# A change to a kernel

A Trainium2 kernel in raw Bass. Each change is traced through the code before it is run; then its result is given, and at the end why.

## The inputs

From the reference program:

~~~python
D_MODEL = 1024
BATCH = 1
SEQ = 256
DEPTH = 1
N_META = 16
POOL_WINDOWS = (2, 4, 8, 16)
N_POOL_GROUPS = 4
POOL_WIDTH = D_MODEL
POOL_GROUP_DIM = POOL_WIDTH // N_POOL_GROUPS
DN_HEADS = 8
DN_HEAD_DIM = 128
DN_WIDTH = DN_HEADS * DN_HEAD_DIM
CONV_WIDTH = 4
CHUNK = 64
N_EXPERT_GROUPS = 4
EXPERTS_PER_GROUP = 8
N_EXPERTS = N_EXPERT_GROUPS * EXPERTS_PER_GROUP
TOP_K_IN_GROUP = 2
D_FF_EXPERT = 512
NORM_EPS = 1e-6
PROJ_SPLITS = [POOL_WIDTH, POOL_WIDTH + 3 * DN_WIDTH, POOL_WIDTH + 4 * DN_WIDTH,
               POOL_WIDTH + 4 * DN_WIDTH + DN_HEADS, POOL_WIDTH + 4 * DN_WIDTH + 2 * DN_HEADS,
               POOL_WIDTH + 4 * DN_WIDTH + 2 * DN_HEADS + D_MODEL]
PROJ_COLS = POOL_WIDTH + 4 * DN_WIDTH + 2 * DN_HEADS + 2 * D_MODEL
kernel_name = "hybrid_pool_gdn_hiermoe_block"
~~~

The reference program's inputs, by name, type and shape:

~~~text
x: float32 [1, 256, 1024]
meta_tokens: float32 [16, 1024]
norm_mix_w: float32 [1, 1024]
w_in: float32 [1, 1024, 7184]
conv_w: float32 [1, 4, 3072]
pool_w: float32 [1, 4, 256, 256]
pool_scale: float32 [1, 1024]
a_log: float32 [1, 8]
dt_bias: float32 [1, 8]
dn_norm_w: float32 [1, 128]
w_out: float32 [1, 1024, 1024]
norm_ffn_w: float32 [1, 1024]
router_group_w: float32 [1, 1024, 4]
router_group_b: float32 [1, 4]
router_expert_w: float32 [1, 1024, 32]
router_expert_b: float32 [1, 32]
expert_w_gate: float32 [1, 4, 8, 1024, 512]
expert_w_up: float32 [1, 4, 8, 1024, 512]
expert_w_down: float32 [1, 4, 8, 512, 1024]
norm_final_w: float32 [1024]
~~~

## The kernel

This version passes the check below. Parts that the changes do not touch are left out, as marked.

~~~python
from contextlib import ExitStack
import numpy as np
import concourse.bass as bass
from concourse import mybir
F32 = mybir.dt.float32
F32R = mybir.dt.float32r
I32 = mybir.dt.int32
U32 = mybir.dt.uint32
ALU = mybir.AluOpType
ACT = mybir.ActivationFunctionType
AX = mybir.AxisListType
P = 128
D = 1024
KT = D // P
META = 16
SEQ = 256
TT = SEQ // P
# ... lines 18 to 31 left out
EXPERTS = GROUPS * PER_GROUP
FF = 512
# ... lines 34 to 39 left out
CHUNK = 4096
SLOTS = 64
# ... lines 42 to 44 left out
RINGS = 3
PAIRS = EXPERTS // 2
QUADS = EXPERTS // 4
PARTS = 4
ROOMS = 2
WIDE = 4 * SLOTS
LOOK = EXPERTS - 8
EARLY = [(1, 0), (1, 1), (1, 2)]
RING_AT = [0, 1, 8, 2, 6, 7, 3, 4, 5]
# ... lines 54 to 62 stand in the diff
ROW_CONV, ROW_MIX, ROW_POOL, ROW_DN, ROWS = 0, 96, 104, 112, 113
FIRST_PIECE = 13
PIECE_STEP = 3
# ... lines 66 to 71 left out
POOL_PARTS = 4
# ... lines 73 to 90 left out
def plan():
    ops, order_of = {}, []
    def op(key, eng, took, deps, due, gets=None, frees=(), table=None, land=0.0):
# ... lines 94 to 269 left out
    def give(key):
# ... lines 271 to 337 left out
SEQ_OF, WHERE, USES, _, _, _ = plan()
# ... lines 339 to 347 left out
def build_block(nc, x, meta_tokens, norm_mix_w, w_in, conv_w, pool_w, pool_scale, a_log, dt_bias, dn_norm_w,
# ... lines 349 to 351 left out
    with ctx:
# ... lines 353 to 363 left out
        S = Named()
        with nc.sbuf_tensor("ring", [P, 9, CHUNK], F32) as ring:
# ... lines 366 to 372 left out
        def take(n, rows=P):
# ... lines 374 to 376 left out
        def take_hall(n, rows=P):
# ... lines 378 to 394 left out
        def chunks(n, rows=CH):
# ... lines 396 to 408 left out
        def aliased(name, shape, dt=F32):
            with nc.sbuf_tensor(name, shape, dt) as t:
# ... lines 411 to 420 left out
        give = sb("give", [P, TT * P], F32R)
        give2 = sb("give2", [P, TT * P], F32R)
        gives = (give, give2)
        desk_at = [0]
        def lay(shape, rows=P):
# ... lines 426 to 444 left out
        spare = sb("spare", [P, CHUNK // 2])
        poolw = spare[:, 0:D].rearrange("p (g a c) -> p g a c", g=2, a=2)
        merged = aliased("merged", [P, KT, SEQ])
        ysb = aliased("ysb", [P, D])
        ylo = sb("ylo", [P, D], F32R)
        yhi = sb("yhi", [P, D], F32R)
        x0 = aliased("x0", [P, TT, D])
        xhi = sb("xhi", [P, TT, D], F32R)
        mhi = xhi[:].rearrange("p i d -> p (i d)")
# ... lines 454 to 460 stand in the diff
        eps = sb("eps", [P, 1])
        prm = take_hall(P)
        prmT = sb("prmT", [P, ROWS])
# ... lines 464 to 476 left out
        def plane(i, rows=CH, n=24):
            return small[0:rows, i, 0:n]
        def plane3(i, rows=CH):
            return (norms[0:rows, i - 32, :] if i >= 32 else small[0:rows, i, 0:24]).rearrange("p (c h) -> p c h", c=NC_)
        X_, AX_, E_, LN_, RL_, SP_, G_, EB_, BETA_, NBETA_, GAM_, EGAM_, CD_, KD_, GL_, SKB_ = range(16)
        MS_, RS_, OSS_, ORS_ = 16, 17, 18, 20
        RKK_, RK_, NB2_, SK2_, QE_ = 32, 33, 34, 35, 36
        banks = ctx.enter_context(nc.psum_tensor("banks", [P, 8, 512], F32))
        pb = [banks[:, i, :] for i in range(8)]
# ... lines 486 to 489 left out
        def lay_bench(shape):
            n = int(np.prod(shape))
            desk_at[0] += n
            assert desk_at[0] <= bench.shape[1], desk_at[0]
            v = bench[:, desk_at[0] - n:desk_at[0]]
            names = "abcd"[:len(shape)]
            return v if len(shape) == 1 else v.rearrange(f"p ({' '.join(names)}) -> p {' '.join(names)}", **dict(zip(names[1:], shape[1:])))
        Gd = spare[0:CH, D:D + LP].rearrange("p (c t) -> p c t", c=NC_)
        xgT = lay_bench([ROOMS, KT, WIDE])
# ... lines 499 to 509 stand in the diff
            return 4 + n % 3
        routw = spare[:, 0:KT * 36].rearrange("p (k n) -> p k n", k=KT)
        rbias = sb("rbias", [P, 36])
        before, every = give[:, 0:P], give[:, P:2 * P]
        ticks = sb("ticks", [P, TT, EXPERTS], F32R)[:]
        rs = sb("rs", [P, TT, 24])
        ru = sb("ru", [P, TT, 16], U32)
        iota_e = sb("iota_e", [P, EXPERTS])
# ... lines 518 to 524 stand in the diff
        gate_v = expert_w_gate[0].rearrange("g e (p k) f -> (g e) p (k f)", p=P)
        up_v = expert_w_up[0].rearrange("g e (p k) f -> (g e) p (k f)", p=P)
        down_v = expert_w_down[0].rearrange("g e (p j) d -> (g e) p (j d)", p=P)
        def filled(eng, key):
            b, n = WHERE[key]
            eng.wait_ge(full[b], n + 1)
            return pb[b]
        def taken(eng, key):
            b, n = WHERE[key]
            eng.wait_ge(free[b], n + 1)
# ... lines 535 to 547 left out
        def low_made(eng, n):
            name, count = LO_AT[n]
            eng.wait_ge(S(name), count)
# ... lines 551 to 557 left out
        def spread(mask, n=CH):
            return mask.rearrange("p (o t) -> p o t", o=1).to_broadcast([CH, NC_, n])
# ... lines 560 to 570 stand in the diff
            eng.wait_ge(S("most"), 1)
            return eng.value_load(mosti[0:1, 0:1], min_val=0, max_val=SEQ)
        def overflow(eng, count, one_pass, rest):
            with eng.If(count <= SLOTS):
                rest(False)
            with eng.Else():
                with eng.Fori(1, PASSES) as ps:
# ... lines 578 to 581 left out
        def _(sp):
# ... lines 583 to 607 left out
            for step in SEQ_OF["sp"]:
                if step[0] == "land" and WIN_SLOTS <= step[1] < len(TILES):
                    n = step[1]
                    load_tile(n)
                    if n in PIECE_AT:
                        c, part = PIECE_AT[n]
                        rows = slice(32 * part, 32 * part + 32)
                        sp.dma_start(ring[rows, RING_AT[c], :], (gate_v, up_v, down_v)[c][0][rows]).then_inc(S(f"first_land{c}"), 16)
# ... lines 616 to 636 left out
            def one_pass(ps):
                base = EXPERTS * ps
                again = not isinstance(ps, int)
                def load(e, c):
                    if e >= RINGS:
                        sp.wait_ge(S(("gu", "gu", "y")[c]), base + (e - RINGS + 1))
                    elif again:
                        sp.wait_ge(S(("gu", "gu", "y")[c]), base)
# ... lines 645 to 651 stand in the diff
                            load(e, c)
# ... lines 653 to 664 stand in the diff
                with sp.Fori(1, PASSES) as ps:
                    one_pass(ps)
# ... lines 667 to 672 left out
        def _(act):
            for i in range(TT):
                act.dma_start(x0[64:128, i, :], x[0, i * P + 64:(i + 1) * P, :]).then_inc(S(f"x_land{i}"), 16)
            def warm(f, n):
                act.wait_ge(S("consts"), CONSTS["eps"])
                nc.scalar.activation(small[:, MS_, 8 + n:9 + n], eps[:], f).then_inc(S("warm"), 1)
            warm(ACT.Sqrt, 0)
            junk = merged[:].rearrange("p k t -> p (k t)")[:, 0:D]
            for n, i in enumerate((2, 0, 1)):
# ... lines 682 to 688 left out
                nc.scalar.activation(small[0:rows, MS_, 4 + i:5 + i], small[0:rows, MS_, i:i + 1], ACT.Sqrt, bias=eps[0:rows]).then_inc(S("rms"), 1)
            def round_tile(n):
# ... lines 691 to 695 left out
                nc.scalar.activation(whi[:, n % HI_SLOTS], win[:, n % WIN_SLOTS].rearrange("p k c -> p (k c)"), ACT.Copy).then_inc(S("whi"), 1)
            def take_tile(n, t, j):
                p = filled(act, ("proj", n))
                if t in "kqv":
# ... lines 700 to 704 left out
                    nc.scalar.activation(acc[:, i, FROM[t]:L], p[:, 0:L - FROM[t]], ACT.Copy, scale=w3).then_inc(S("tap3"), 1)
# ... lines 706 to 724 left out
            for step in SEQ_OF["act"]:
                kind = step[0]
                if kind == "uhi":
# ... lines 728 to 731 left out
                    nc.scalar.activation(uhi[:, k, :], pb[k][:, 0:L], ACT.Copy, scale=prmT[:, ROW_MIX + k:ROW_MIX + k + 1]).then_inc(S("uhi"), 1)
# ... lines 733 to 735 left out
                if kind == "abT":
                    p = filled(act, ("abp",))
                    act.wait_ge(S("consts"), CONSTS["abz"])
                    takes(nc.scalar.activation(abT[:, PAD:LP], p[0:16, 0:L], ACT.Copy), ("abp",))
                if kind == "axp":
                    act.wait_ge(S("xa"), 1)
                    nc.scalar.activation(plane(AX_), plane(X_), ACT.Abs).then_inc(S("a_chain"), 1)
                    act.wait_ge(S("a_chain"), 1)
                    nc.scalar.activation(plane(E_), plane(AX_), ACT.Exp, scale=-1.0).then_inc(S("a_chain"), 1)
                    p = filled(act, ("abt",))
# ... lines 746 to 752 stand in the diff
                    nc.scalar.activation(plane(KD_), plane(GL_), ACT.Exp).then_inc(S("egam"), 1)
                    p = filled(act, ("gamp",))
                    takes(nc.scalar.activation(plane(CD_, P), p[:, 32:56], ACT.Exp), ("gamp",))
# ... lines 756 to 759 left out
                if kind == "mixhi":
                    k = step[1]
                    act.wait_ge(S("mixed"), k + 1)
                    nc.scalar.activation(mhi[:, k * SEQ:(k + 1) * SEQ], merged[:, k, :], ACT.Copy).then_inc(S("mixhi"), 1)
# ... lines 764 to 769 left out
                if kind == "silu":
# ... lines 771 to 777 left out
                    nc.scalar.activation(kqv[:, h % KQV, i, PAD + FROM[t]:LP], acc[:, i, FROM[t]:L], ACT.Silu).then_inc(S("silu"), 1)
# ... lines 779 to 784 left out
                if kind == "rk":
                    h = step[1]
                    act.wait_ge(S("rkk"), h + 1)
                    nc.scalar.activation(plane3(RK_)[:, :, h:h + 1], plane3(RKK_)[:, :, h:h + 1], ACT.Sqrt).then_inc(S("rk"), 1)
                if kind == "ac":
# ... lines 790 to 794 left out
                    for r in range(3):
                        rows = slice(32 * r, 32 * r + 32)
                        nc.scalar.activation(Ac[rows, h % 2], Ab[rows, h % 2, :, rows], ACT.Copy).then_inc(S("ac"), 1)
# ... lines 798 to 832 left out
                        nc.scalar.activation(o1s[:, 0, :], osb[:, c, :], ACT.Square, scale=float(P) ** -0.5,
                                             accum_out=small[0:CH, OSS_, c:c + 1]).then_inc(S("oss"), 1)
# ... lines 835 to 841 stand in the diff
            warm(ACT.Sqrt, 2)
            act.wait_ge(S("gain_land"), 16)
            def cast(n):
                k, i = n % KT, n // KT
                act.wait_ge(S("turned"), KT + n + 1)
                nc.scalar.activation(x2T[:, k, i * P:(i + 1) * P], pb[turn_bank(n)][:, 0:P], ACT.Copy, scale=gain[:, k:k + 1]).then_inc(S("uT"), 1)
# ... lines 848 to 852 left out
            def root_mean(i):
                act.wait_ge(S("ms"), 3 + i + 1)
                nc.scalar.activation(rs[:, i, 22:23], rs[:, i, 0:1], ACT.Sqrt, bias=eps[:]).then_inc(S("rms"), 1)
# ... lines 856 to 865 left out
            for i in range(TT):
                act.wait_ge(S("rinv"), i + 1)
                nc.scalar.activation(xhi[:, i, :], xn[:, i, :], ACT.Copy, scale=rs[:, i, 1:2]).then_inc(S("xhi"), 1)
            act.wait_ge(S("logits"), TT)
            nc.scalar.activation(kept[:, D:2 * D], xres[:, 1, :], ACT.Copy).then_inc(S("kept"), 1)
# ... lines 871 to 877 left out
            for i in range(TT):
                act.wait_ge(S("rexp_in"), i + 1)
                nc.scalar.activation(rs[:, i, 8:12], rt[:, i, 1, 0:GROUPS], ACT.Exp, bias=rs[:, i, 2:3],
                                     accum_out=rs[:, i, 3:4]).then_inc(S("rexp"), 1)
                nc.scalar.activation(rs[:, i, 4:5], rs[:, i, 5:6], ACT.Exp).then_inc(S("rexp"), 1)
            def one_pass(ps):
                base = EXPERTS * ps
                again = not isinstance(ps, int)
# ... lines 886 to 929 stand in the diff
                    n = 2 * i + half
                    act.wait_ge(S("experts_done") if over else S("closed"), 1 if over else n + 1)
                    if n:
                        act.wait_ge(S("ms_last"), n)
                    nc.scalar.activation(junk3, pb[n][:], ACT.Square, scale=1.0 / 32.0, accum_out=rs[:, i, 12 + half:13 + half]).then_inc(S("ms_last"), 1)
                def root(i):
                    act.wait_ge(S("ms_sum"), i + 1)
                    nc.scalar.activation(rs[:, i, 15:16], rs[:, i, 14:15], ACT.Sqrt, bias=eps[:]).then_inc(S("rms_last"), 1)
# ... lines 938 to 945 left out
                nc.scalar.activation(xn[:, 1, 0:512], xn[:, 1, 0:512], ACT.Copy, scale=rs[:, 1, 21:22]).then_inc(S("final_side"), 1)
# ... lines 947 to 952 left out
        def _(pool):
# ... lines 954 to 962 left out
            pool.sem_inc(S("consts"), 1)
# ... lines 964 to 987 left out
            def low_tile(n):
                pool.wait_ge(S("whi"), n + 1)
                w = win[:, n % WIN_SLOTS].rearrange("p k c -> p (k c)")
                for part in range(POOL_PARTS):
                    cols = slice(part * D // POOL_PARTS, (part + 1) * D // POOL_PARTS)
# ... lines 993 to 1080 left out
        def _(dve):
# ... lines 1082 to 1088 left out
            for n, i in enumerate((2, 0, 1)):
# ... lines 1090 to 1093 left out
                for half in range(2):
                    cols = slice(half * 512, half * 512 + 512)
# ... lines 1096 to 1109 left out
            for step in SEQ_OF["dve"]:
# ... lines 1111 to 1116 left out
                if kind == "xa":
                    p = filled(dve, ("abt",))
                    dve.wait_ge(S("bias_land"), 2 * 16)
                    V.tensor_tensor(plane3(X_), p[0:CH, 0:48].rearrange("p (c n) -> p c n", c=3)[:, :, 0:8], bc8[:, 1:2, :].to_broadcast([CH, 3, 8]),
                                    ALU.add).then_inc(S("xa"), 1)
                    dve.wait_ge(S("xa"), 1)
                if kind == "beta":
                    taken(dve, ("abt",))
                    chain(V.tensor_scalar(plane(BETA_), plane(EB_), 1.0, None, ALU.add))
                    chain(V.reciprocal(plane(BETA_), plane(BETA_)))
# ... lines 1127 to 1133 stand in the diff
                if kind == "kdarg":
                    p = filled(dve, ("gamp",))
                    chain(V.tensor_copy(plane(GAM_), p[0:CH, 0:24]))
                    V.tensor_tensor(plane(GL_), p[0:CH, 32:56], plane(GAM_), ALU.subtract).then_inc(S("kdarg"), 1)
# ... lines 1138 to 1142 left out
                if kind == "taps":
# ... lines 1144 to 1150 left out
                    for tap in (2, 1, 0):
# ... lines 1152 to 1157 left out
                        else:
                            ins.then_inc(S("conv"), 1)
                            dve.wait_ge(S("conv"), 3 * j + i + 1)
                            dve.sem_inc(free[WHERE[("proj", n)][0]], 1)
                if kind == "zg":
# ... lines 1163 to 1165 left out
                    V.scalar_tensor_tensor(zs[:, j % 2, :], thB[:, :], 1.0, zs[:, j % 2, :], ALU.add, ALU.mult).then_inc(S("zg"), 1)
                if kind == "norm":
                    h = step[1]
                    p = filled(dve, ("nn", h))
                    def cols(i):
                        return plane3(i)[:, :, h:h + 1]
                    takes(V.tensor_scalar(sums[:, NC_:2 * NC_], p[0:CH, 0:NC_], EPS, None, ALU.add), ("nn", h))
                    g = filled(dve, ("G", h))
                    chain(V.tensor_tensor(Gd, c3(g[0:CH, 0:LP]), ident[0:CH, 0:CH].rearrange("p (o t) -> p o t", o=1).to_broadcast([CH, NC_, CH]), ALU.mult))
                    chain(V.tensor_reduce(sums[:, 0:NC_], Gd, AX.X, ALU.add))
                    chain(V.tensor_scalar(sums[:, 0:NC_], sums[:, 0:NC_], EPS, None, ALU.add))
                    taken(dve, ("nn", h))
# ... lines 1178 to 1186 stand in the diff
                    if h:
                        dve.wait_ge(S("darg"), 2 * h)
                    takes(V.tensor_tensor(rel[:], c3(p[0:CH, 0:LP]), per_token(GAM_, h, CH), ALU.subtract), ("gam", h))
# ... lines 1190 to 1201 left out
                if kind == "base":
# ... lines 1203 to 1209 left out
                    chain(V.tensor_tensor(Tc[:, h % 2], Tmp[:, 0], unit.rearrange("p (o t) -> p o t", o=1).to_broadcast([CH, NC_, 32]), ALU.add))
                    V.transpose(out=Uc[:, h % 2], in_=Tc[:, h % 2]).then_inc(S("base"), 1)
                if kind == "kb":
# ... lines 1213 to 1219 stand in the diff
                    h = step[1]
                    dve.wait_ge(S("kb"), h + 1)
                    if h == 0:
# ... lines 1223 to 1227 left out
                    takes(V.tensor_tensor(Kd[:, h % 3], c3(p[0:CH, 0:NC_ * P]), per_token(KD_, h, P), ALU.mult), ("KT", h))
# ... lines 1229 to 1366 left out
                V.tensor_tensor(plan[:, :, i], pb[4 + 2 * i][:, 64 * i:64 * i + EXPERTS], ticks[:, i, :].bitcast(F32), ALU.mult).then_inc(S("plan"), 1)
# ... lines 1368 to 1398 left out
            def one_pass(ps):
                again = not isinstance(ps, int)
                experts, pairs, parts = EXPERTS * ps, PAIRS * ps, QUADS * PARTS * ps
                def slots_of(q):
                    dve.wait_ge(S("gathered"), parts + q * PARTS)
# ... lines 1404 to 1408 left out
                def bring(q, part):
                    n = q * PARTS + part
                    dve.wait_ge(S("gathered"), parts + (n + 1))
                    if part == 0 and (again or q >= ROOMS):
                        dve.wait_ge(S("gu"), experts + (4 * q - 4))
                    per = KT // PARTS
                    gains = gain[:, per * part:per * (part + 1)].rearrange("p (k o) -> p k o", o=1)
                    V.tensor_tensor(xgT[:, q % ROOMS, per * part:per * (part + 1), :],
                                    pb[FIRST_BANK[part] if q == 0 and not again else 4][:].rearrange("p (k s) -> p k s", k=per),
                                    gains.to_broadcast([P, per, WIDE]), ALU.mult).then_inc(S("xgT"), 1)
                def lower(i):
                    for half in range(2):
                        cols = slice(half * 512, (half + 1) * 512)
# ... lines 1422 to 1427 stand in the diff
                    dve.wait_ge(S("fewer"), TT * ps)
                if again:
                    slots_of(0)
                    for part in range(PARTS):
# ... lines 1432 to 1440 left out
                for e in range(EXPERTS):
                    q, j, i, g = e // 4, e % 4, e // 2, e % 2
                    if g == 0 and i >= 2:
# ... lines 1444 to 1479 stand in the diff
                    cols = slice(half * 512, (half + 1) * 512)
                    dve.wait_ge(S("ms_last"), 2 * i + half + 1)
                    V.tensor_tensor(xn[:, i, cols], pb[2 * i + half][:], wfin[:, cols], ALU.mult).then_inc(S("gained"), 1)
                def total(i):
                    dve.wait_ge(S("ms_last"), 2 * i + 2)
                    V.tensor_tensor(rs[:, i, 14:15], rs[:, i, 12:13], rs[:, i, 13:14], ALU.add).then_inc(S("ms_sum"), 1)
# ... lines 1486 to 1506 left out
        def _(pe):
# ... lines 1508 to 1511 left out
            pe.wait_ge(S("consts"), CONSTS["ident"])
# ... lines 1513 to 1529 left out
            def parts(o, hi, lo, k, lo_at):
# ... lines 1531 to 1726 left out
            def logit(n):
# ... lines 1728 to 1730 left out
                ins = T.matmul(pb[7][:, 0:36], x2T[:, k, i * P:(i + 1) * P], routw[:, k, :], start=(k == 0), stop=(k == KT - 1),
                               skip_group_check=True)
# ... lines 1733 to 1765 left out
            def one_pass(ps):
                again = not isinstance(ps, int)
                experts, pairs, parts = EXPERTS * ps, PAIRS * ps, QUADS * PARTS * ps
                def gather(q, part, k):
                    n = q * PARTS + part
                    per = KT // PARTS
                    if k == 0:
                        pe.wait_ge(S("hot"), QUADS * ps + q + 2)
                        pe.wait_ge(S("xgT"), parts + n - 2)
# ... lines 1775 to 1782 left out
                def gather_first():
# ... lines 1784 to 1801 left out
                    for t in range(TT):
                        products(xhi, PARTS - 1, t)
                    for t in range(TT):
                        pe.wait_ge(S("xlo"), TT + t + 1)
# ... lines 1806 to 1817 stand in the diff
                    if not first:
# ... lines 1819 to 1834 stand in the diff
                    ins.then_inc(S("gu"), 1)
                def spread(i):
                    pe.wait_ge(S("give"), pairs + (i + 1))
                    for half in range(2):
                        pe.wait_ge(S("ylo"), 2 * (PAIRS - 1) * ps + (2 * i + half + 1))
                        for t in range(TT):
                            for y in (yhi, ylo):
# ... lines 1842 to 1871 stand in the diff
                def down(e):
                    pe.wait_ge(S("hT"), experts + (e + 1))
                    if e == 0 and not again:
# ... lines 1875 to 1888 stand in the diff
                    q, j = e // 4, e % 4
                    if q + 1 < QUADS:
                        for k in range(KT // PARTS):
                            gather(q + 1, j, k)
                if again:
                    for part in range(PARTS):
                        for k in range(KT // PARTS):
# ... lines 1896 to 1908 stand in the diff
                        if not again:
                            for n in SEEDS_AT.get(e, ()):
# ... lines 1911 to 1926 stand in the diff
                if over:
                    pe.sem_inc(S("experts_done"), 1)
# ... lines 1929 to 1953 left out
~~~

## The check

Each version is built for the chip and then run in the instruction-level simulator with its race detector on. The run must end, and the outputs must be finite and agree with the reference within bounds. A version can fail by a data race, a semaphore race, a deadlock, NaN or inf, wrong values, a read of memory that it has not written, or a refusal by the build. The simulator fills memory that was never written with NaN and refuses most reads of bytes that still belong to an earlier tile.

## Change 1, to the kernel above

~~~diff
--- before.py
+++ after.py
@@ -54,9 +54,11 @@
 CAST_ACT = [0, 1, 2, 3, 4, 10, 11, 12, 13, 14, 15]
 SEEDS_AT = {0: [2], 1: [3]}
 FIRST_BANK = [5, 4, 7, 6]
-YS = 2 * EXPERTS - 1
+YS = 2 * EXPERTS - 2
+GIVES = PAIRS + 1
 LAG = 2
-SHORT = (EXPERTS - 1) % RINGS
+HTS = LAG + 2
+PIECES = {(EXPERTS - 1, 1): 4, (EXPERTS - 1, 2): 4, (EXPERTS - 2, 2): 2}
 WARM = 16
 BRIDGE = 4
 KQV = 4
@@ -454,7 +456,8 @@
         def mixed_low(k):
             return (ylo, yhi)[k // 4][:, k % 4 * SEQ:(k % 4 + 1) * SEQ]
         wfin = spare[:, 0:D]
-        ylast = ring[:, RING_AT[3 * ((EXPERTS - 2) % RINGS)], 0:D]
+        closing_ring = ring[:, RING_AT[3 * ((EXPERTS - 2) % RINGS)], 0:D]
+        ylasts = closing_ring[:, 0:512], closing_ring[:, 512:D]
         gain = sb("gain", [P, KT])
         ident = sb("ident", [P, P])
         ones = sb("ones", [P, P])
@@ -499,11 +502,13 @@
         rt = bench[:, KT * WIDE:KT * WIDE + TT * 18 * 32].rearrange("p (a b c) -> p a b c", a=TT, b=18)
         xres = bench[:, 0:TT * D].rearrange("p (i d) -> p i d", i=TT)
         junk2 = bench[:, KT * WIDE + TT * 18 * 32:KT * WIDE + TT * 18 * 32 + D]
-        hmid = lay_bench([FF])[0:SLOTS]
+        hmid_all = lay_bench([FF])
+        hmid = hmid_all[0:SLOTS]
         hotw = lay_bench([TT, 2, SLOTS])
         plan = lay_bench([EXPERTS, 2 * TT])
         wslot = lay_bench([2])
-        hT = spare[:, D:D + (LAG + 1) * 4 * SLOTS].rearrange("p (n j s) -> p n j s", n=LAG + 1, j=4)
+        hmid_last = hmid_all[:, 0:FF // 2].rearrange("p (j c) -> p j c", j=2)
+        hT = spare[:, D:D + HTS * 4 * SLOTS].rearrange("p (n j s) -> p n j s", n=HTS, j=4)
         x2T = merged
         kept = merged[:].rearrange("p k t -> p (k t)")
         def turn_bank(n):
@@ -518,7 +523,7 @@
         iota_g = sb("iota_g", [P, EXPERTS])
         iota_c = sb("iota_c", [P, SLOTS])
         below = sb("below", [P, P])
-        share = xgT[:, 0, 0, :]
+        shares = xgT[:, 0, 0, :], xgT[:, 0, 1, :]
         most = sb("most", [P, 8])
         mosti = sb("mosti", [P, 1], I32)
         w_in_v = w_in[0].rearrange("(k p) n -> p k n", p=P)
@@ -560,11 +565,11 @@
         def load_chunk(eng, e, c):
             dst = ring[:, RING_AT[3 * (e % RINGS) + c], :]
             src = (gate_v, up_v, down_v)[c][e]
-            if e == EXPERTS - 1 and c:
-                parts, name = ((2, "last_up_land"), (4, "last_down_land"))[c - 1]
+            if (e, c) in PIECES:
+                parts = PIECES[e, c]
                 dst2, src2 = (v.rearrange("p (s m) -> p s m", s=parts) for v in (dst, src))
                 for n in range(parts):
-                    eng.dma_start(dst2[:, n, :], src2[:, n, :]).then_inc(S(f"{name}{n}"), 16)
+                    eng.dma_start(dst2[:, n, :], src2[:, n, :]).then_inc(S(f"piece_land{e}_{c}_{n}"), 16)
             else:
                 eng.dma_start(dst, src).then_inc(S(f"w_land{3 * (e % RINGS) + c}"), 16)
         def fullest(eng):
@@ -645,7 +650,7 @@
                     load_chunk(sp, e, c)
                 if again:
                     sp.wait_ge(S("closed"), 4 * ps)
-                    sp.sem_inc(S("reload"), 1)
+                    sp.sem_inc(S("pass_begun"), 1)
                 for e in range(RINGS):
                     for c in range(3):
                         if again or (e and (e, c) not in EARLY):
@@ -653,12 +658,16 @@
                 if not again:
                     sp.wait_ge(S("logits"), TT)
                     sp.dma_start(wfin, norm_final_w[None, :].to_broadcast([P, D])).then_inc(S("wf_land"), 16)
-                for e in range(RINGS, EXPERTS + LAG):
-                    if e < EXPERTS:
-                        load(e, 0)
-                        load(e, 1)
+                for e in range(RINGS, EXPERTS - 1):
+                    load(e, 0)
+                    load(e, 1)
                     if e - LAG >= RINGS:
                         load(e - LAG, 2)
+                load(EXPERTS - 3, 2)
+                load(EXPERTS - 1, 0)
+                load(EXPERTS - 1, 1)
+                load(EXPERTS - 2, 2)
+                load(EXPERTS - 1, 2)
             one_pass(0)
             count = fullest(sp)
             with sp.If(count > SLOTS):
@@ -746,7 +755,7 @@
                     takes(nc.scalar.activation(plane3(EB_), p[0:CH, 0:48].rearrange("p (c n) -> p c n", c=3)[:, :, 8:16], ACT.Exp, scale=-1.0), ("abt",))
                 if kind == "aln":
                     act.wait_ge(S("a_chain"), 2)
-                    nc.scalar.activation(plane(LN_), plane(E_), ACT.Ln, bias=1.0).then_inc(S("lnp"), 1)
+                    nc.scalar.activation(plane(LN_), plane(E_), ACT.Ln, bias=1.0).then_inc(S("a_chain"), 1)
                 if kind == "egam":
                     act.wait_ge(S("kdarg"), 1)
                     nc.scalar.activation(plane(EGAM_), plane(GAM_), ACT.Exp).then_inc(S("egam"), 1)
@@ -835,7 +844,7 @@
                 if kind == "ort":
                     h = step[1]
                     act.wait_ge(S("oss"), 3 * h + 3)
-                    act.wait_ge(S("qe"), h + 1)
+                    act.wait_ge(S("qe"), 2 * h + 2)
                     for c in range(NC_):
                         nc.scalar.activation(small[0:CH, ORS_, 4 + c:5 + c], small[0:CH, OSS_, c:c + 1], ACT.Sqrt,
                                              bias=norms[:, QE_ - 32, c * 8 + h:c * 8 + h + 1]).then_inc(S("orms"), 1)
@@ -886,44 +895,52 @@
                 def bring_y(e):
                     n = e + base
                     pair, g = e // 2, e % 2
-                    last = e == EXPERTS - 1
                     act.wait_ge(S("y"), n + 1)
-                    if g == 0 and e < EXPERTS - 2 and (again or pair):
+                    if g == 0 and (again or pair):
                         act.wait_ge(S("given"), 2 * (pair + (PAIRS - 1) * ps))
-                    if e == EXPERTS - 2 and again:
-                        act.wait_ge(S("closed"), 4 * ps)
-                    to = ysb if e < EXPERTS - 2 else ylast
-                    for half in range(1 if last else 2):
-                        nc.scalar.activation(to[g * SLOTS:(g + 1) * SLOTS, half * 512:(half + 1) * 512],
-                                             pb[4 if last else 7][half * 64:half * 64 + SLOTS, :], ACT.Copy).then_inc(S("ysb"), 1)
-                    if g == 1 and not last:
+                    for half in range(2):
+                        nc.scalar.activation(ysb[g * SLOTS:(g + 1) * SLOTS, half * 512:(half + 1) * 512],
+                                             pb[7][half * 64:half * 64 + SLOTS, :], ACT.Copy).then_inc(S("ysb"), 1)
+                    if g == 1:
                         act.wait_ge(S("ysb"), YS * ps + 2 * e + 2)
-                        act.wait_ge(S("give"), PAIRS * ps + (pair + 1))
+                        act.wait_ge(S("give"), GIVES * ps + (pair + 1))
                         for half in range(2):
                             nc.scalar.activation(yhi[:, half * 512:(half + 1) * 512], ysb[:, half * 512:(half + 1) * 512],
                                                  ACT.Copy, scale=wslot[:, pair % 2:pair % 2 + 1]).then_inc(S("yhi"), 1)
+                def bring_last(g):
+                    act.wait_ge(S("y"), base + EXPERTS - 1 + g)
+                    if again and g == 0:
+                        act.wait_ge(S("closed"), 4 * ps)
+                    nc.scalar.activation(ylasts[g], pb[7 - 2 * g][:], ACT.Copy).then_inc(S("ysb"), 1)
                 for e in range(EXPERTS):
                     n = e + base
                     first = e == 0 and not again
                     act.wait_ge(S("gu"), n + 1)
                     if not first:
                         act.wait_ge(S("hTp"), n)
-                    nc.scalar.activation(hmid.rearrange("s (j p) -> s p j", j=4), pb[5][SLOTS:2 * SLOTS].rearrange("s (p j) -> s p j", j=4),
-                                         ACT.Silu).then_inc(S("sgate"), 1)
+                    if e < EXPERTS - 1:
+                        nc.scalar.activation(hmid.rearrange("s (j p) -> s p j", j=4), pb[5][SLOTS:2 * SLOTS].rearrange("s (p j) -> s p j", j=4),
+                                             ACT.Silu).then_inc(S("sgate"), 1)
+                    else:
+                        nc.scalar.activation(hmid_last.rearrange("s j p -> s p j"), pb[5][:, 0:FF // 2].rearrange("s (p j) -> s p j", j=2),
+                                             ACT.Silu).then_inc(S("sgate"), 1)
+                    if e == EXPERTS - 1:
+                        bring_y(EXPERTS - 4)
+                        bring_y(EXPERTS - 3)
+                        if not again:
+                            warm(ACT.Sqrt, 3)
                     act.wait_ge(S("hTp"), n + 1)
-                    if e >= LAG + 1:
-                        act.wait_ge(S("y"), n - LAG)
+                    if e >= HTS:
+                        act.wait_ge(S("y"), n - HTS + 1)
                     elif again:
                         act.wait_ge(S("y"), base)
-                    nc.scalar.activation(hT[:, e % (LAG + 1)], pb[6][:, 0:4 * SLOTS].rearrange("p (j s) -> p j s", j=4), ACT.Copy).then_inc(S("hT"), 1)
-                    if e >= LAG:
+                    nc.scalar.activation(hT[:, e % HTS], pb[6][:, 0:4 * SLOTS].rearrange("p (j s) -> p j s", j=4), ACT.Copy).then_inc(S("hT"), 1)
+                    if LAG <= e < EXPERTS - 2:
                         bring_y(e - LAG)
                     if e == LOOK and not again:
                         counted.append(fullest(act))
-                if not again:
-                    warm(ACT.Sqrt, 3)
-                for e in range(EXPERTS - LAG, EXPERTS):
-                    bring_y(e)
+                for g in range(2):
+                    bring_last(g)
             def finish(over):
                 junk3 = bench[:, ROOMS * KT * WIDE:ROOMS * KT * WIDE + 512]
                 def square(i, half):
@@ -1127,7 +1144,7 @@
                     chain(V.tensor_scalar(plane(NBETA_), plane(BETA_), -1.0, None, ALU.mult))
                 if kind == "g":
                     chain(V.tensor_scalar(plane(RL_), plane(X_), 0.0, None, ALU.max))
-                    dve.wait_ge(S("lnp"), 1)
+                    dve.wait_ge(S("a_chain"), 3)
                     chain(V.tensor_tensor(plane(SP_), plane(RL_), plane(LN_), ALU.add))
                     dve.wait_ge(S("ea"), 1)
                     V.scalar_tensor_tensor(plane3(G_), plane3(SP_), -1.0, bc8[:, 2:3, :].to_broadcast([CH, 3, 8]), ALU.mult, ALU.mult).then_inc(S("g"), 1)
@@ -1178,9 +1195,9 @@
                     V.reciprocal(cols(RKK_), sums[:, 0:NC_].rearrange("p (c o) -> p c o", o=1)).then_inc(S("rkk"), 1)
                     dve.wait_ge(S("rkk"), h + 1)
                     V.tensor_tensor(cols(NB2_), cols(NBETA_), cols(RKK_), ALU.mult).then_inc(S("nb2"), 1)
-                    V.tensor_tensor(cols(SK2_), cols(SKB_), cols(RKK_), ALU.mult).then_inc(S("sk2"), 1)
+                    V.tensor_tensor(cols(SK2_), cols(SKB_), cols(RKK_), ALU.mult).then_inc(S("qe"), 1)
                     V.tensor_scalar(cols(QE_), sums[:, NC_:2 * NC_].rearrange("p (c o) -> p c o", o=1), EPS * P, None, ALU.mult).then_inc(S("qe"), 1)
-                    dve.wait_ge(S("qe"), h + 1)
+                    dve.wait_ge(S("qe"), 2 * h + 2)
                 if kind == "rel":
                     h = step[1]
                     p = filled(dve, ("gam", h))
@@ -1213,7 +1230,7 @@
                     h = step[1]
                     if h >= 2:
                         filled(dve, ("wT", h - 2))
-                    dve.wait_ge(S("sk2"), h + 1)
+                    dve.wait_ge(S("qe"), 2 * h + 2)
                     p = filled(dve, ("KT", h))
                     V.tensor_tensor(Kb[:, h % 2], c3(p[0:CH, 0:NC_ * P]), per_token(SK2_, h, P), ALU.mult).then_inc(S("kb"), 1)
                 if kind == "kd":
@@ -1422,6 +1439,13 @@
                         dve.wait_ge(S("yhi"), 2 * (PAIRS - 1) * ps + (2 * i + half + 1))
                         V.scalar_tensor_tensor(ylo[:, cols], ysb[:, cols], wslot[:, i % 2:i % 2 + 1], yhi[:, cols].bitcast(F32),
                                                ALU.mult, ALU.subtract).then_inc(S("ylo"), 1)
+                def weights(a, b, turned_before):
+                    if again or a:
+                        dve.wait_ge(S("givep"), turned_before)
+                    for t in range(TT):
+                        for f, e in enumerate((a, b)):
+                            ins = V.tensor_scalar(hotw[:, t, f, :], iota_c[:], plan[:, e, t:t + 1], plan[:, e, TT + t:TT + t + 1], ALU.is_equal, ALU.mult)
+                    ins.then_inc(S("hotw"), 1)
                 if again:
                     for i in range(TT):
                         V.tensor_scalar(plan[:, :, i], plan[:, :, i], -float(SLOTS), None, ALU.add).then_inc(S("fewer"), 1)
@@ -1444,36 +1468,37 @@
                         lower(i - 2)
                     if j == 0 and q + 1 < QUADS and (again or q):
                         slots_of(q + 1)
+                    alone = e >= EXPERTS - 2
+                    if e == EXPERTS - 1:
+                        weights(e, e, GIVES * ps + PAIRS)
+                        lower(PAIRS - 2)
+                        dve.wait_ge(S("up_last"), 1 * ps + 1)
                     dve.wait_ge(S("sgate"), experts + (e + 1))
-                    V.tensor_tensor(hmid.rearrange("s (j p) -> s p j", j=4), pb[5][0:SLOTS].rearrange("s (p j) -> s p j", j=4),
-                                    hmid.rearrange("s (j p) -> s p j", j=4), ALU.mult).then_inc(S("hmid"), 1)
+                    if e < EXPERTS - 1:
+                        V.tensor_tensor(hmid.rearrange("s (j p) -> s p j", j=4), pb[5][0:SLOTS].rearrange("s (p j) -> s p j", j=4),
+                                        hmid.rearrange("s (j p) -> s p j", j=4), ALU.mult).then_inc(S("hmid"), 1)
+                    else:
+                        V.tensor_tensor(hmid_last.rearrange("s j p -> s p j"), pb[4][:, 0:FF // 2].rearrange("s (p j) -> s p j", j=2),
+                                        hmid_last.rearrange("s j p -> s p j"), ALU.mult).then_inc(S("hmid"), 1)
                     if g == 0:
-                        if again or i:
-                            dve.wait_ge(S("givep"), pairs + i)
-                        for t in range(TT):
-                            for f in range(2):
-                                ins = V.tensor_scalar(hotw[:, t, f, :], iota_c[:], plan[:, e + f, t:t + 1], plan[:, e + f, TT + t:TT + t + 1], ALU.is_equal, ALU.mult)
-                        ins.then_inc(S("hotw"), 1)
+                        weights(e, e if alone else e + 1, GIVES * ps + i)
                     if q + 1 < QUADS:
                         bring(q + 1, j)
-                    if g == 1:
-                        dve.wait_ge(S("givep"), pairs + (i + 1))
-                        if i < PAIRS - 1:
-                            if i >= 2:
-                                dve.wait_ge(S("given"), 2 * (PAIRS - 1) * ps + 2 * (i - 1))
-                            elif again:
-                                dve.wait_ge(S("given"), 2 * (PAIRS - 1) * ps)
-                                dve.wait_ge(S("yhi"), 2 * (PAIRS - 1) * ps)
-                            V.tensor_reduce(wslot[:, i % 2:i % 2 + 1], pb[6][:, FF // 2:FF // 2 + TT * P], AX.X, ALU.add).then_inc(S("wslot"), 1)
-                            V.tensor_scalar(gives[i % 2][:], pb[6][:, FF // 2:FF // 2 + TT * P], 0.0, None, ALU.is_gt).then_inc(S("give"), 1)
-                            dve.wait_ge(S("wslot"), (PAIRS - 1) * ps + (i + 1))
-                        else:
-                            V.tensor_copy(share, pb[6][:, FF // 2:FF // 2 + TT * P]).then_inc(S("give"), 1)
+                    if alone:
+                        dve.wait_ge(S("givep"), GIVES * ps + PAIRS + g)
+                        V.tensor_copy(shares[g], pb[6][:, FF // 2:FF // 2 + TT * P]).then_inc(S("give"), 1)
+                    elif g == 1:
+                        dve.wait_ge(S("givep"), GIVES * ps + (i + 1))
+                        if i >= 2:
+                            dve.wait_ge(S("given"), 2 * (PAIRS - 1) * ps + 2 * (i - 1))
+                        elif again:
+                            dve.wait_ge(S("given"), 2 * (PAIRS - 1) * ps)
+                            dve.wait_ge(S("yhi"), 2 * (PAIRS - 1) * ps)
+                        V.tensor_reduce(wslot[:, i % 2:i % 2 + 1], pb[6][:, FF // 2:FF // 2 + TT * P], AX.X, ALU.add).then_inc(S("wslot"), 1)
+                        V.tensor_scalar(gives[i % 2][:], pb[6][:, FF // 2:FF // 2 + TT * P], 0.0, None, ALU.is_gt).then_inc(S("give"), 1)
+                        dve.wait_ge(S("wslot"), (PAIRS - 1) * ps + (i + 1))
                     if e == LOOK and not again:
                         counted.append(fullest(dve))
-                lower(PAIRS - 2)
-                dve.wait_ge(S("y"), experts + EXPERTS)
-                V.tensor_copy(ylast[SLOTS:2 * SLOTS, 512:1024], pb[4][SLOTS:2 * SLOTS, :]).then_inc(S("ysb_side"), 1)
             def finish(over):
                 dve.wait_ge(S("wf_land"), 16)
                 def gained(i, half):
@@ -1806,12 +1831,14 @@
                         ins = products(xlo, PARTS - 1, t)
                     ins.then_inc(S("gathered"), 1)
                 def landed(e, c):
-                    short = c and e % RINGS == SHORT
                     if e == 0 and not again:
                         pe.wait_ge(S(f"first_land{c}"), 4 * 16)
                         return
+                    short = sum(k == c and n % RINGS == e % RINGS for n, k in PIECES)
                     loads = ps * (uses(EXPERTS, e % RINGS, RINGS) - short) - (e % RINGS == 0)
                     pe.wait_ge(S(f"w_land{3 * (e % RINGS) + c}"), 16 * (loads + (e // RINGS + 1)))
+                def piece(e, c, n):
+                    pe.wait_ge(S(f"piece_land{e}_{c}_{n}"), 16 * ps + 16)
                 def gate_up(e):
                     q, j = e // 4, e % 4
                     first = e == 0 and not again
@@ -1819,16 +1846,13 @@
                         pe.wait_ge(S("xgT"), parts + PARTS * (q + 1) - 2)
                         pe.wait_ge(S("hmid"), experts + e)
                     landed(e, 0)
-                    if e < EXPERTS - 1:
-                        landed(e, 1)
+                    landed(e, 1)
                     w = [ring[:, RING_AT[3 * (e % RINGS) + c], :].rearrange("p (k f) -> p k f", k=KT) for c in range(2)]
                     for kt in range(KT):
                         if first and kt % 4 == 0:
                             pe.wait_ge(S("xgT_side"), kt // 4 * 2 + 2)
                         if first and kt % 4 == 2:
                             pe.wait_ge(S("xgT"), kt // 4 + 1)
-                        if e == EXPERTS - 1 and kt % (KT // 2) == 0:
-                            pe.wait_ge(S(f"last_up_land{kt // (KT // 2)}"), 16 * ps + 16)
                         for c in range(2):
                             ins = T.matmul(pb[5][(1 - c) * SLOTS:(2 - c) * SLOTS, :], xgT[:, q % ROOMS, kt, j * SLOTS:(j + 1) * SLOTS],
                                            w[c][:, kt, :], start=(kt == 0), stop=(kt == KT - 1), skip_group_check=True)
@@ -1842,30 +1866,50 @@
                                 ins = T.matmul(pb[2 * t + half], gives[i % 2][:, t * P:(t + 1) * P], y[:, half * 512:(half + 1) * 512],
                                                start=False, stop=True, skip_group_check=True)
                         ins.then_inc(S("given"), 1)
-                def spread_last():
-                    pe.wait_ge(S("give"), pairs + PAIRS)
-                    pe.wait_ge(S("ysb"), YS * (ps + 1))
+                def product_last(c):
+                    e = EXPERTS - 1
+                    if c == 0:
+                        pe.wait_ge(S("xgT"), parts + PARTS * (e // 4 + 1) - 2)
+                        pe.wait_ge(S("hmid"), experts + e)
+                        landed(e, 0)
+                    w = ring[:, RING_AT[3 * (e % RINGS) + c], :].rearrange("p (k q h j) -> p k h q j", k=KT, h=2, j=2)
+                    for kt in range(KT):
+                        if c == 1 and kt % (KT // PIECES[e, 1]) == 0:
+                            piece(e, 1, kt // (KT // PIECES[e, 1]))
+                        for half in range(2):
+                            ins = T.matmul(pb[5 - c][half * 64:half * 64 + SLOTS, 0:FF // 2], xgT[:, e // 4 % ROOMS, kt, e % 4 * SLOTS:(e % 4 + 1) * SLOTS],
+                                           w[:, kt, half], start=(kt == 0), stop=(kt == KT - 1), skip_group_check=True)
+                    ins.then_inc(S(("gu", "up_last")[c]), 1)
+                def spread_alone(g):
+                    pe.wait_ge(S("give"), GIVES * ps + PAIRS + g)
+                    pe.wait_ge(S("ysb"), YS * (ps + 1) - 1 + g)
                     for t in range(TT):
                         for half in range(2):
-                            if half == 1:
-                                pe.wait_ge(S("ysb_side"), 1 * ps + 1)
-                            ins = T.matmul(pb[2 * t + half], share[:, t * P:(t + 1) * P], ylast[:, half * 512:(half + 1) * 512],
+                            rows = slice(half * SLOTS, (half + 1) * SLOTS)
+                            ins = T.matmul(pb[2 * t + half], shares[g][rows, t * P:(t + 1) * P], ylasts[g][rows],
                                            start=False, stop=True, skip_group_check=True)
-                            ins.then_inc(S("closed"), 1)
+                            if g:
+                                ins.then_inc(S("closed"), 1)
                 def turn_mid(e):
                     pe.wait_ge(S("hmid"), experts + (e + 1))
                     if again or e:
                         pe.wait_ge(S("hT"), experts + e)
                     if e % 2 == 0 and (again or e):
-                        pe.wait_ge(S("give"), pairs + e // 2)
+                        pe.wait_ge(S("give"), GIVES * ps + e // 2)
+                    if e == EXPERTS - 1:
+                        pe.wait_ge(S("give"), GIVES * ps + PAIRS)
                     if again:
-                        pe.sem_inc(S("turn_over"), 1)
-                    for b in range(4):
-                        ins = T.transpose(pb[6][:, b * SLOTS:(b + 1) * SLOTS], hmid[:, b * P:(b + 1) * P], ident[0:SLOTS, 0:SLOTS])
+                        pe.sem_inc(S("pass_begun"), 1)
+                    if e < EXPERTS - 1:
+                        for b in range(4):
+                            ins = T.transpose(pb[6][:, b * SLOTS:(b + 1) * SLOTS], hmid[:, b * P:(b + 1) * P], ident[0:SLOTS, 0:SLOTS])
+                    else:
+                        for b in range(2):
+                            ins = T.transpose(pb[6][:, 0:4 * SLOTS].rearrange("p (h b s) -> p b h s", h=2, b=2)[:, b], hmid_last[:, b, :], ident[:])
                     ins.then_inc(S("hTp"), 1)
-                def turn_give(i):
-                    pe.wait_ge(S("hotw"), pairs + (i + 1))
-                    pe.wait_ge(S("hT"), experts + (2 * i + 2))
+                def turn_give(n, e):
+                    pe.wait_ge(S("hotw"), GIVES * ps + n)
+                    pe.wait_ge(S("hT"), experts + (e + 1))
                     for t in range(TT):
                         ins = T.transpose(pb[6][:, FF // 2 + t * P:FF // 2 + (t + 1) * P], hotw[:, t].rearrange("p g s -> p (g s)"), ident[:])
                     ins.then_inc(S("givep"), 1)
@@ -1875,14 +1919,15 @@
                         pe.wait_ge(S("most"), 1)
                     if (again or e) and e < EXPERTS - 1:
                         pe.wait_ge(S("ysb"), YS * ps + 2 * e)
-                    if e < EXPERTS - 1:
+                    if (e, 2) not in PIECES:
                         landed(e, 2)
                     w = ring[:, RING_AT[3 * (e % RINGS) + 2], :].rearrange("p (j d) -> p j d", j=4)
                     for j in range(4):
-                        if e == EXPERTS - 1:
-                            pe.wait_ge(S(f"last_down_land{j}"), 16 * ps + 16)
+                        n = PIECES.get((e, 2), 0)
+                        if n and j % (4 // n) == 0:
+                            piece(e, 2, j // (4 // n))
                         for half in range(2):
-                            ins = T.matmul(pb[4 if e == EXPERTS - 1 else 7][half * 64:half * 64 + SLOTS, :], hT[:, e % (LAG + 1), j, :], w[:, j, half * 512:(half + 1) * 512],
+                            ins = T.matmul(pb[5 if e == EXPERTS - 1 else 7][half * 64:half * 64 + SLOTS, :], hT[:, e % HTS, j, :], w[:, j, half * 512:(half + 1) * 512],
                                            start=(j == 0), stop=(j == 3), skip_group_check=True)
                     ins.then_inc(S("y"), 1)
                 def gather_next(e):
@@ -1896,13 +1941,16 @@
                             gather(0, part, k)
                 else:
                     gather_first()
-                for e in range(EXPERTS):
+                for e in range(EXPERTS - 1):
                     i, g = e // 2, e % 2
                     gate_up(e)
-                    if e >= LAG:
+                    if LAG <= e < EXPERTS - 2:
                         down(e - LAG)
                         turn_mid(e)
                         gather_next(e)
+                    elif e == EXPERTS - 2:
+                        turn_mid(e)
+                        down(e - LAG)
                     else:
                         if e == 0 and not again:
                             count_all()
@@ -1911,16 +1959,22 @@
                                 seed(n)
                         gather_next(e)
                         turn_mid(e)
-                    if g:
-                        turn_give(i)
-                    elif i >= 2:
+                    if g or e == EXPERTS - 2:
+                        turn_give(i + 1, e)
+                    if g == 0 and i >= 2:
                         spread(i - 2)
                     if e == LOOK and not again:
                         counted.append(fullest(pe))
+                down(EXPERTS - 3)
+                product_last(0)
+                product_last(1)
+                spread(PAIRS - 2)
+                turn_mid(EXPERTS - 1)
+                turn_give(GIVES, EXPERTS - 1)
                 down(EXPERTS - 2)
+                spread_alone(0)
                 down(EXPERTS - 1)
-                spread(PAIRS - 2)
-                spread_last()
+                spread_alone(1)
                 if again:
                     pe.wait_ge(S("closed"), 4 * ps + 4)
             def finish(over):
~~~

### Trace

1. The hunks, in order:
 - Constants: `YS` 63→62, `GIVES` = 17, `HTS` = 4; `PIECES` holds (31,1):4, (31,2):4, (30,2):2.
 - `ylast` becomes `ylasts`, two 512-column halves of ring slot 0.
 - `hmid_last` is a [128, 2, 128] view of the 512-column `hmid_all`; `hT` gets 4 rooms.
 - `share` becomes `shares`, two 256-column strips of `xgT` room 0.
 - `load_chunk` uses `piece_land…` semaphores; `reload` and `turn_over` become `pass_begun`.
 - The SP load order of experts 29 to 31 is rewritten.
 - `lnp` is folded into `a_chain`, and `sk2` into `qe`.
 - ACT: `bring_y`, `bring_last`, a silu for expert 31, and the placement of `bring_y`.
 - DVE: `weights`, an `alone` branch, a wait on `up_last`, the expert 31 product; `ysb_side` is removed.
 - PE: `landed`, `piece`, `product_last` (banks 5 and 4), `spread_alone`, `turn_mid`, `turn_give(n, e)`, `down` (bank 7, or 5 for expert 31), and a new loop tail.

2. Space. `hT` ends at D + 4*4*64 = 1024 + 1024 = 2048, and `spare` has `CHUNK // 2` = 2048 columns. It fits exactly. `hmid_all` reserves the same 512 columns as before. Both `shares` are existing `xgT` memory.

3. Is `a_chain` 3 met only by the Ln? The printed ACT increments are Abs (1), Exp (2) and Ln (3), with waits between. `dve.wait_ge(S("a_chain"), 3)` is met by the Ln. For `qe`, head h adds two increments on DVE, SK2 and then QE; both consumers wait for 2h + 2, so both writes of head h are covered. `pass_begun` is incremented by SP and PE, and no printed line waits on it.

4. Is the layout of expert 31 right? The ring view has f = 4q + 2h + j. Half h goes to rows 64h, column 2q + j. `hmid_last[64h+s, j, q]` holds f = 4q + 2h + j. The transpose for b writes column (2h + b)*64 + s, which is `hT[:, 3, 2h+b, s]`, and `down` pairs j' = 2h + b with f = 4p + j'. The numbers agree. Whether the builder takes a transpose output with two free dims is not settled by a printed line. The Trainium skill page on PSUM warns that stepped outputs of 1- and 2-byte transposes land at other addresses; these are fp32.

5. Does `product_last` overwrite a live bank? Bank 5: `hmid` ≥ 31 means DVE has read expert 30. Bank 4: `xgT` ≥ 4*8 - 2 = 30 is the last `bring`. Both close. ACT's silu writes `hmid_all` after `hTp` ≥ 31, so the transposes of expert 30 have read it.

6. Counts of `give`, `givep` and `hotw`, first pass. Pairs 0 to 14 give 15, expert 30 gives 16, expert 31 gives 17. At e=30 PE runs `turn_give(16, 30)`, and DVE's `weights(30, 30, 15)` makes `hotw` 16 before it waits `givep` ≥ 16. That closes. The unchanged line in `spread`, `pairs + (i + 1)`, counts 16 per pass against 17 now. In a later pass it is too weak, but the following `ylo` wait depends on `yhi`, and ACT made `yhi` after `give` ≥ 17*ps + pair + 1. The order still holds.

7. `spread_alone` has half 0 on rows 0-63 into banks 0 and 2, and half 1 on rows 64-127 into banks 1 and 3. The Trainium skill page on PSUM forbids two row tiles in one bank at once; inside this function each bank sees a single row tile. `shares[0]` is written after `sgate` ≥ 31, so PE has finished with room 0 (quad 6, experts 24 to 27).

8. `ysb` by hand, ps = 0. `bring_y` adds 2 per expert.
 - First trip with a bring: at e=2, `bring_y(0)` makes 2. PE at e=3 runs `down(1)`, which waits `ysb` ≥ 2. Met.
 - Middle: at e=16, `bring_y(14)` makes 30; PE at e=17 runs `down(15)`, waiting 30. Met.
 - e=29: `bring_y(27)` makes 56. PE at e=30 runs `turn_mid(30)` and then `down(28)`, waiting `2*28` = 56. Met.
 - e=30 on ACT: `if LAG <= e < EXPERTS - 2` is 2 <= 30 < 30, false. No bring is issued; `ysb` stays 56.

9. What does PE need next? After the loop the printed order is `down(EXPERTS - 3)`, `product_last(0)`, `product_last(1)`. `down(29)` meets `if (again or e) and e < EXPERTS - 1: pe.wait_ge(S("ysb"), YS*ps + 2*e)`, so it waits `ysb` ≥ 58. Who makes 57 and 58? Only `bring_y(28)`.

10. Where is `bring_y(28)`? It stands in ACT's e=31 trip under `if e == EXPERTS - 1:` and after the silu. That trip starts with `act.wait_ge(S("gu"), n + 1)`, which is `gu` ≥ 32. `gu` is incremented once per `gate_up(0..30)`, giving 31, and the 32nd comes from `ins.then_inc(S(("gu", "up_last")[c]), 1)` with c = 0, in `product_last(0)`. That stands behind `down(29)` on the PE stream.

11. Can anything else break the cycle? Another `ysb` source: the total is 30*2 from `bring_y` plus 2 from `bring_last`, which is 62 = `YS`, so no earlier surplus is budgeted. `bring_last` comes later on ACT. Another `gu` source: SP waits and the next pass's base count 32 per pass, so there is no spare increment. Each engine's sequencer stops at its own wait, so the silu and `product_last` cannot pass theirs. PE waits for ACT's `bring_y(28)`, ACT waits for PE's `product_last(0)`: a closed cycle, independent of timing and data.

12. Do the other engines reach this point? DVE at e=30: `lower(13)` needs `yhi` 28 from `bring_y(27)`, available. `shares[0]` is copied after `givep` 16. At e=31 it makes `hotw` 17, and then `lower(14)` waits `yhi` 30 behind the stuck ACT. PE reaches `down(29)` after `spread(13)`, whose `ylo` 28 is made. SP: `load(29, 2)` waits `y` ≥ 27, `load(31, 0)` waits `gu` ≥ 29, and `load(30, 2)` waits `y` ≥ 28. All are met, and SP stops only at `load(31, 2)`, which needs `y` ≥ 29, given by `down(28)`. Nothing stalls earlier.

13. Weighing. The cycle of steps 9 to 11 is certain on every schedule in the first pass. The weak `give` wait is harmless. The remaining uncertainty is a build refusal of the split transpose output, or an unseen `ysb` increment. The forecast is a hang at expert 31: PE at `ysb` ≥ 58 with 56 reached, ACT at `gu` ≥ 32 with 31 reached.

Verdict before the run: it deadlocks (chance of passing: 4 in 100).

### Result

The version deadlocked.

~~~text
DeadlockException: Deadlock detected!
simulate(): machine quiescent with 7 timeline(s) still parked — deadlock:
  Core 0: ACT waits for PE, PE waits for ACT.
  The program has branches, so an instruction said to be still to come may never run.
  Core 0: ACT is stuck at I-2052 (EventSemaphore, just before kernel.py:925): s_gu (Sem145) is 31 and must be >= 32. PE I-10569 (Matmult, kernel.py:1880) would add 1, but comes 25 instructions after I-10542, where PE is stuck; 32 more instructions would add to it.
  Core 0: PE is stuck at I-10542 (EventSemaphore, just before kernel.py:1930): s_ysb (Sem211) is 56 and must be >= 58. ACT I-2056 (Activation, kernel.py:902) would add 1, but comes 3 instructions after I-2052, where ACT is stuck; 67 more instructions would add to it.
  Core 0: DVE is stuck at I-4858 (TensorScalarPtr, kernel.py:1440): s_yhi (Sem213) is 28 and must be >= 29. ACT I-2063 (Activation, kernel.py:908) would add 1, but comes 8 instructions after I-2052, where ACT is stuck; 31 more instructions would add to it.
  Core 0: PL is stuck at I-12876 (EventSemaphore): barrier_Pool_Activation_PE_DVE_SP_gather (Sem96) is 0 and must be >= 4. ACT I-12867 (Drain, just after kernel.py:965) would add 1, but comes 347 instructions after I-2052, where ACT is stuck; 3 more instructions would add to it.
  Core 0: SP is stuck at I-691 (DMACopy, kernel.py:677): s_final (Sem163) is 0 and must be >= 1. DVE I-4883 (TensorScalarPtr, kernel.py:1522) would add 1, but comes 14 instructions after I-4858, where DVE is stuck; 3 more instructions would add to it.
~~~

## Trying a fix

Steps 8 to 11 hold: PE at `s_ysb` 56 of 58 is `down(29)`; ACT at `s_gu` 31 of 32 precedes `bring_y(28)`. The repair must issue `bring_y(28)` before ACT's `gu` wait; the tail of e=30 keeps PE's new order.

~~~diff
--- before.py
+++ after.py
@@ -926,5 +926,4 @@
                                              ACT.Silu).then_inc(S("sgate"), 1)
                     if e == EXPERTS - 1:
-                        bring_y(EXPERTS - 4)
                         bring_y(EXPERTS - 3)
                         if not again:
@@ -936,5 +935,5 @@
                         act.wait_ge(S("y"), base)
                     nc.scalar.activation(hT[:, e % HTS], pb[6][:, 0:4 * SLOTS].rearrange("p (j s) -> p j s", j=4), ACT.Copy).then_inc(S("hT"), 1)
-                    if LAG <= e < EXPERTS - 2:
+                    if LAG <= e < EXPERTS - 1:
                         bring_y(e - LAG)
                     if e == LOOK and not again:
~~~

At e=30 ACT has made `hT` 31, so PE runs `turn_give(16, 30)` and `spread(13)`, giving `given` 28; `down(28)` gave `y` 29. `bring_y(28)` then makes `ysb` 58, `down(29)` passes, and `product_last(0)` raises `gu` to 32. The `ysb` total stays 62. `bring_y(29)` feeds `lower(14)` and `spread(14)`. The remaining risk is a race or wrong values in the new tail, which the hang hid; the printed counts close, so passing is likely. Chance of passing: 82 in 100.

The patched version passed the check.

The run confirms that the cycle is gone and that the new tail passes; it was not run on a chip. The patch cures the fault and gives up only the place of `bring_y(28)` behind the silu of expert 31. "The repair must issue `bring_y(28)` before ACT's `gu` wait" is too strong: calling `product_last(0)` before `down(EXPERTS - 3)` on PE would also break the cycle, untested. Later passes are not shown to have run.

## Why change 1 failed

The deciding rule comes from the code: two in-order streams deadlock when each stands at a wait that only increments later in the other can meet.

Two orders protected these lines before the change. ACT ran `bring_y(e - LAG)` in every trip from `LAG` on, so expert 28 was brought at e=30. PE ran `gate_up(31)` ahead of `down(29)`.

A chip would be harmed too (not run). The Trainium skill's page on debugging hangs names unsatisfiable semaphore waits as a cause of hangs.

The trace in hindsight. The forecast was right, with the right cause. Steps 8 to 11 decided it.

Step 12 has two false statements:
- "`lower(14)` waits `yhi` 30": its first half waits 2*14 + 0 + 1 = 29, as the message says.
- "SP stops only at `load(31, 2)`": that load needs `y` 31 - 3 + 1 = 29, and `down(0)` to `down(28)` give 29. The message has SP later, at `s_final`.

The result settles the doubt about an unseen `ysb` increment. The build also took the split transpose output. The weak `give` wait of step 6 stays in the patched version; step 6's `yhi` and `ylo` chain covers it.

To carry over. When a change moves a wait or an increment on one of two engines that wait for each other, list both streams around the trips it touches. Check that the increment each wait needs does not stand behind a wait on the other stream that can only be met by an increment after the first wait.
